# A change to a kernel

A Trainium2 kernel in raw Bass. Each change is traced through the code before it is run; then its result is given, and at the end why.

## The inputs

From the reference program:

~~~python
D_MODEL = 1024
BATCH = 1
SEQ = 1024
DEPTH = 2
N_MIXERS = 2
N_ATTN_LAYERS = (DEPTH + 1) // 2
N_POOL_LAYERS = DEPTH // 2
N_HEADS = 8
HEAD_DIM = D_MODEL // (2 * N_HEADS)
V_DIM = 2 * HEAD_DIM
QK_WIDTH = 2 * N_HEADS * HEAD_DIM
ROT_DIM = HEAD_DIM // 4
ROPE_THETA = 500000.0
Q_BLOCK = 128
SUBLN_EPS = 1e-5
POOL_WINDOWS = (2, 4, 8, 16)
N_POOL_GROUPS = len(POOL_WINDOWS)
POOL_GROUP_DIM = D_MODEL // N_POOL_GROUPS
N_GROUPS = 4
EXPERTS_PER_GROUP = 8
N_EXPERTS = N_GROUPS * EXPERTS_PER_GROUP
TOP_K = 2
D_EXPERT = D_MODEL // 2
MOE_BLOCK = 128
ROUTER_BIAS_SCALE = 0.01
DEEPNORM_ALPHA = (2 * DEPTH) ** 0.25
DEEPNORM_BETA = (8 * DEPTH) ** -0.25
LN_EPS = 1e-5
CHUNK = 64
EPS = 1e-6
ROPE_THETA_2 = 10000.0
RET_HEADS = 4
RET_HEAD_DIM = 64
RET_WIDTH = RET_HEADS * RET_HEAD_DIM
MLA_HEADS = 8
MLA_NOPE = 64
MLA_ROPE = 32
MLA_V = 64
MLA_WIDTH = MLA_HEADS * MLA_V
MLA_Q_RANK = 256
MLA_KV_RANK = 128
GLA_HEADS = 4
GLA_DK = 32
GLA_DV = 64
GLA_KWIDTH = GLA_HEADS * GLA_DK
def setup_inputs(seed=0):
    out = dict(first_inputs(seed))
    for name, value in second_inputs(seed + 1).items():
        if name != "x":
            out[name + "_2"] = value
    return out
def setup_inputs(seed=0):
    import zlib
    import numpy as np
    out = dict(_drawn_inputs(seed))
    spreads = {}
    factors = {'attn_lk1': 3.566,
     'attn_lq2': 4.2,
     'attn_sub_g': 4.379,
     'pool_scale': 6.112,
     'moe_b_grp_router': 6.973,
     'moe_b_exp_router': 5.045,
     'norm_w_2': 6.9,
     'ada_b_2': 2.87,
     'mla_q_norm_2': 8.0,
     'w_uq_2': 2.723,
     'mla_kv_norm_2': 8.0,
     'gla_b_g2_2': 8.0,
     'gla_norm_2': 8.0,
     'final_norm_2': 2.874}
    for name, (base, spread) in spreads.items():
        noise = np.random.default_rng([zlib.crc32(name.encode()), seed]).standard_normal(out[name].shape)
        drawn = base * np.exp(spread * noise) if base else spread * noise
        out[name] = jnp.asarray(drawn.astype(out[name].dtype))
    for name, factor in factors.items():
        out[name] = (out[name] * factor).astype(out[name].dtype)
    return out
~~~

## The kernel

This version passes the check below. Parts that the changes do not touch are left out, as marked.

~~~python
import math
from contextlib import ExitStack
import numpy as np
import concourse.bass as bass
from concourse import mybir
F32 = mybir.dt.float32
I32 = mybir.dt.int32
ALU = mybir.AluOpType
ACT = mybir.ActivationFunctionType
AX = mybir.AxisListType
P = 128
SEQ = 1024
D = 1024
TILES = SEQ // P
KC = D // P
HALF = 512
# ... lines 17 to 22 left out
ALPHA = 4 ** 0.25
# ... lines 24 to 34 left out
RH, RD = 4, 64
# ... lines 36 to 40 left out
COLS = {}
# ... lines 42 to 47 left out
NCHUNK = 6
CW = IN_COLS // NCHUNK
def constant_parts():
# ... lines 51 to 71 left out
    scale = RD ** -0.5
# ... lines 73 to 83 left out
class Phase:
# ... lines 85 to 90 left out
    def sb(self, name, shape, dt=F32):
        return self.stack.enter_context(self.nc.sbuf_tensor(f"{self.name}_{name}", shape, dt))
    def ps(self, name, shape):
        return self.stack.enter_context(self.nc.psum_tensor(f"{self.name}_{name}", shape, F32))
    def sem(self, name):
        s = self.nc.alloc_semaphore(f"{self.name}_{name}")
        self.sems.append(s)
        return s
# ... lines 99 to 103 left out
class Chain:
    def __init__(self, eng, sem, base=0):
        self.eng, self.sem, self.base, self.n = eng, sem, base, 0
    def __call__(self, ins):
        self.n += 1
        ins.then_inc(self.sem, 1)
        return ins
    def wait(self):
        self.eng.wait_ge(self.sem, self.base + self.n)
def rows(ap, i):
    return ap[i * P:(i + 1) * P, :] if isinstance(i, int) else ap[bass.ds(i * P, P), :]
# ... lines 115 to 118 left out
def settle(eng):
    eng.sem_inc(SETTLED[-1], 1)
def phase_qkv(nc, K, x, w_qkv, qkv, y=None):
    with Phase(nc, "qkv") as ph:
        w = ph.sb("w", [P, KC, QKV])
        xin = ph.sb("x", [P, D])
        xT = ph.sb("xT", [P, KC, P])
# ... lines 126 to 128 left out
        acc = ph.ps("acc", [P, NCHUNK, HALF])
        w_in = [ph.sem(f"w_in{c}") for c in range(NCHUNK)]
        x_in, tp_ready, xT_ready = (ph.sem(n) for n in ("x_in", "tp_ready", "xT_ready"))
        acc_ready, row_ready, stored, rope = (ph.sem(n) for n in ("acc_ready", "row_ready", "stored", "rope"))
        rot_done, zero_set, zeroed = ph.sem("rot_done"), ph.sem("zero_set"), ph.sem("zeroed")
        zero = ph.sb("zero", [P, D])
        with nc.Block() as block:
            @block.sync
            def _(sp):
# ... lines 138 to 144 left out
                def store(i):
                    sp.wait_ge(rot_done, i + 1)
                    sp.dma_start(rows(qkv, i), row[:, :]).then_inc(stored, 16)
# ... lines 148 to 156 left out
            def _(pool):
                pool.memset(zero[:, :], 0.0).then_inc(zero_set, 1)
# ... lines 159 to 208 left out
def phase_attention(nc, K, name, q, k, v, out, maps, dk, dv, mask, scale, lam_parts=None, sub_g=None):
# ... lines 210 to 214 left out
    with Phase(nc, name) as ph:
# ... lines 216 to 224 left out
        qk_in, v_in, tp_ready, tp_copied, s_ready, exp_done, bias_ready, a_ready, o_ready, o_done, stored, own = (
# ... lines 226 to 228 left out
        if diff:
# ... lines 230 to 235 left out
            ms, rstd, half = (ph.sb(n, [P, TILES]) for n in ("ms", "rstd", "half"))
            l_in, l_sum, l_exp, ms_ready, rstd_ready, normed = (
                ph.sem(n) for n in ("l_in", "l_sum", "l_exp", "ms_ready", "rstd_ready", "normed"))
            out_ready = normed
        with nc.Block() as block:
            @block.sync
            def _(sp):
# ... lines 243 to 245 left out
                def store(h):
                    if diff:
                        sp.wait_ge(normed, h + 1)
                    else:
                        sp.wait_ge(o_done, TILES * h + TILES + 2)
                    sp.dma_start(out(h), o_sb[:, :, :]).then_inc(stored, 16)
# ... lines 252 to 311 left out
            def _(act):
# ... lines 313 to 318 left out
                with act.Fori(0, HEADS) as h:
# ... lines 320 to 325 left out
                    def exps(i):
                        n = (i + 1) * P
                        for m in range(maps):
                            u = i * maps + m
                            act.wait_ge(bias_ready, U * h + u + 1)
                            act.activation(prob[:, i % 2, m, 0:n], s_ps[:, u % 2, 0:n], ACT.Exp, bias=bias[:, u:u + 1],
                                           scale=scale, accum_out=total[:, u:u + 1]).then_inc(exp_done, 1)
# ... lines 333 to 343 left out
            def _(dve):
# ... lines 345 to 362 left out
                dve.sem_inc(stored, 16)
                with dve.Fori(0, HEADS) as h:
                    ch = Chain(dve, own, per_head * h + first)
                    def biases(i):
                        n = (i + 1) * P
                        for m in range(maps):
# ... lines 369 to 372 left out
                            ch(dve.reduce_max(mx[:, u:u + 1], s_ps[:, u % 2, 0:n], axis=AX.X))
                            ch.wait()
                            dve.tensor_scalar(bias[:, u:u + 1], mx[:, u:u + 1], -scale, None, ALU.mult).then_inc(bias_ready, 1)
                    def combine(i):
# ... lines 377 to 380 left out
                        if diff:
# ... lines 382 to 386 left out
                            dve.scalar_tensor_tensor(prob[:, i % 2, 0, 0:n], prob[:, i % 2, 0, 0:n], inv[:, u:u + 1],
                                                     prob[:, i % 2, 1, 0:n], ALU.mult, ALU.subtract).then_inc(a_ready, 1)
                    def evacuate(i):
                        dve.wait_ge(o_ready, TILES * h + i + 1)
                        if i == 0:
                            dve.wait_ge(stored, 16 * h + 16)
# ... lines 393 to 406 left out
                    if diff:
# ... lines 408 to 410 left out
                        ch(dve.reduce_sum(ms[:, :], sq[:, :, :], axis=AX.X))
                        ch.wait()
                        dve.tensor_scalar(ms[:, :], ms[:, :], 1.0 / dv, LN_EPS, ALU.mult, ALU.add).then_inc(ms_ready, 1)
                        dve.wait_ge(rstd_ready, h + 2)
                        ch(dve.tensor_tensor(o_sb[:, :, :], o_sb[:, :, :], rstd[:, :].unsqueeze(2).to_broadcast([P, TILES, dv]), ALU.mult))
                        ch.wait()
                        dve.tensor_tensor(o_sb[:, :, :], o_sb[:, :, :], gsub[:, :].unsqueeze(1).to_broadcast([P, TILES, dv]),
                                          ALU.mult).then_inc(normed, 1)
                    assert ch.n == per_head, ch.n
            if diff:
                @block.gpsimd
                def _(pool):
                    pool.memset(half[:, :], -0.5).then_inc(rstd_ready, 1)
                    pool.wait_ge(rstd_ready, 1)
                    with pool.Fori(0, HEADS) as h:
                        pool.wait_ge(ms_ready, h + 1)
                        pool.tensor_tensor(rstd[:, :], ms[:, :], half[:, :], ALU.pow).then_inc(rstd_ready, 1)
def with_constants(nc, stack, consts, body):
    parts = constant_parts()
    width = sum(a.shape[1] for a in parts.values())
    held = stack.enter_context(nc.sbuf_tensor("constants", [P, width], F32))
    K, at = {}, 0
    for name, a in parts.items():
        K[name] = held[:, at:at + a.shape[1]]
        at += a.shape[1]
    SETTLED.append(nc.alloc_semaphore("settled"))
    with Phase(nc, "load") as ph:
        loaded = ph.sem("loaded")
        with nc.Block() as block:
            @block.sync
            def _(sp):
                sp.dma_start(held[:, :], consts).then_inc(loaded, 16)
                sp.wait_ge(loaded, 16)
    body(K)
def diff_attention(nc, K, qkv, lam_parts, sub_g, mix):
    def heads(base, width, ap=None):
# ... lines 447 to 452 stand in the diff
    ch.wait()
    settle(dve)
    ch(dve.bn_aggr(mv[:, :], stats[:, :, :]))
    ch.wait()
    dve.tensor_scalar(mv[:, 1:2], mv[:, 1:2], LN_EPS, None, ALU.add).then_inc(ms_ready, 1)
def phase_out_norm(nc, K, name, mix, w_out, h_in, g, b, w_gr, b_gr, w_er, b_er, h_out, logits):
    NL = GROUPS + EXPERTS
    with Phase(nc, name) as ph:
        w = ph.sb("w", [P, KC, D])
        wr = ph.sb("wr", [P, KC, NL])
        br = ph.sb("br", [P, NL])
        gb = ph.sb("gb", [P, 2, D])
        xin, res, r, hn = (ph.sb(n, [P, D]) for n in ("x", "res", "r", "hn"))
        xT, hT = ph.sb("xT", [P, KC, P]), ph.sb("hT", [P, KC, P])
        stats, mv = ph.sb("stats", [P, 2, 6]), ph.sb("mv", [P, 2])
        rstd, half = ph.sb("rstd", [P, 1]), ph.sb("half", [P, 1])
        tp = ph.ps("tp", [P, 2, 4, P])
        acc = ph.ps("acc", [P, 2, HALF])
        lg = ph.ps("lg", [P, 1, HALF])
# ... lines 472 to 479 stand in the diff
                sp.dma_start(xin[:, :], mix[0:P, :]).then_inc(x_in, 16)
                for c in range(2):
                    load_columns(sp, w, w_out, c, HALF, w_in[c])
                sp.dma_start(res[:, :], h_in[0:P, :]).then_inc(res_in, 16)
                for n, row in enumerate((g, b)):
                    sp.dma_start(gb[:, n, :], row.partition_broadcast(P)).then_inc(small_in, 16)
                sp.dma_start(wr[:, :, 0:GROUPS], w_gr.rearrange("(k p) n -> p k n", p=P)).then_inc(small_in, 16)
                sp.dma_start(wr[:, :, GROUPS:NL], w_er.rearrange("(k p) n -> p k n", p=P)).then_inc(small_in, 16)
                sp.dma_start(br[:, 0:GROUPS], b_gr.partition_broadcast(P)).then_inc(small_in, 16)
                sp.dma_start(br[:, GROUPS:NL], b_er.partition_broadcast(P)).then_inc(small_in, 16)
                def turn(i, transposed):
                    sp.wait_ge(tp_ready, transposed)
                    sp.dma_start(xin[:, :], rows(mix, i + 1)).then_inc(x_in, 16)
                    sp.wait_ge(r_ready, 2 * i + 4)
                    sp.dma_start(res[:, :], rows(h_in, i + 1)).then_inc(res_in, 16)
                    sp.wait_ge(h_ready, i + 1)
                    sp.dma_start(rows(h_out, i), hn[:, :]).then_inc(stored, 16)
                turn(0, 2)
                with sp.Fori(1, TILES - 1) as i:
                    turn(i, 4 * i)
                sp.wait_ge(h_ready, TILES)
                sp.dma_start(rows(h_out, TILES - 1), hn[:, :]).then_inc(stored, 16)
                sp.wait_ge(stored, 16 * (TILES + 1))
            @block.tensor
            def _(pe):
                def transposes(src, n):
                    for bnk in range(2):
                        pe.wait_ge(tp_copied, 2 * n + bnk + 1)
# ... lines 508 to 538 stand in the diff
                act.sem_inc(tp_copied, 1)
                def copies(dst, n):
                    for bnk in range(2):
# ... lines 542 to 550 stand in the diff
                dve.sem_inc(r_ready, 1)
                dve.sem_inc(r_ready, 1)
                dve.sem_inc(lg_done, 1)
                dve.sem_inc(stored, 16)
                def norm(i, ch):
                    dve.wait_ge(res_in, 16 * i + 16)
                    for c in range(2):
                        s = slice(c * HALF, (c + 1) * HALF)
                        dve.wait_ge(acc_ready, 2 * i + c + 1)
# ... lines 560 to 589 stand in the diff
    with Phase(nc, name) as ph:
        def t3(n, w=EXPERTS):
            return ph.sb(n, [P, T, w])
        def t2(n, w=T):
            return ph.sb(n, [P, w])
        gmax, gsum, v1, v2, ex, w1, w2, ones_c = (t2(n) for n in ("gmax", "gsum", "v1", "v2", "ex", "w1", "w2", "pr"))
        ge, G4, rank4 = t3("ge", GROUPS), t3("G4", GROUPS), t3("rank4", GROUPS)
        em, em2, M1, M2, M, S, R, Q, q1, Dst, tmp = (t3(n) for n in (
            "em", "em2", "M1", "M2", "M", "S", "R", "Q", "q1", "Dst", "tmp"))
        S8 = t2("S8", EXPERTS)
        ones = ph.sb("ones", [P, P])
        cnt, nov, cum, ob, obe, zero = (t2(n, EXPERTS) for n in ("cnt", "nov", "cum", "ob", "obe", "zero"))
        d1, d2, s1, s2, b1, b2 = (t2(n) for n in ("d1", "d2", "s1", "s2", "b1", "b2"))
        A = ph.sb("A", [P, T, 2, P])
        B = ph.sb("B", [P, T, 2, BCOLS])
# ... lines 605 to 612 left out
        own, m_ready, ranked, exp_in, exp_out, ab_ready, tok_ready = (ph.sem(n) for n in (
            "own", "m_ready", "ranked", "exp_in", "exp_out", "ab_ready", "tok_ready"))
        with nc.Block() as block:
            @block.scalar
            def _(act):
                act.wait_ge(exp_in, 1)
                act.activation(ge[:, :, :], ge[:, :, :], ACT.Exp).then_inc(exp_out, 1)
                act.wait_ge(exp_in, 2)
                act.activation(ex[:, :], ex[:, :], ACT.Exp).then_inc(exp_out, 1)
            @block.tensor
            def _(pe):
                pe.wait_ge(m_ready, 1)
                nc.tensor.matmul(pr[:, :, :], K["before"], M[:, :, :], start=True, stop=False)
                nc.tensor.matmul(pr[:, :, :], ones[:, :], S[:, :, :], start=False, stop=True)
                nc.tensor.matmul(pc[:, :], ones[:, :], S8[:, :], start=True, stop=True).then_inc(ranked, 1)
                pe.wait_ge(ab_ready, 1)
                for t in range(T):
                    for c in range(2):
                        last = nc.tensor.matmul(pt[:, :], A[:, t, c, :], B[:, t, c, :], start=(t + c == 0),
                                                stop=(t == T - 1 and c == 1))
                last.then_inc(tok_ready, 1)
            @block.vector
            def _(dve):
                ch = Chain(dve, own)
# ... lines 637 to 643 left out
                def wide(a, w):
                    return a.unsqueeze(2).to_broadcast([P, T, w])
                def first_max(out, src, top, w, work, rev):
                    tt(work, src, wide(top, w), ALU.is_equal)
                    tt(work, work, rev, ALU.mult)
                    step(dve.reduce_max(w1[:, :], work, axis=AX.X))
# ... lines 650 to 655 left out
                revx = revs[:, :].unsqueeze(1).to_broadcast([P, T, EXPERTS])
                revg = revs[:, 0:GROUPS].unsqueeze(1).to_broadcast([P, T, GROUPS])
                gl, el = logits[:, :, 0:GROUPS], logits[:, :, GROUPS:NL]
                step(dve.reduce_max(gmax[:, :], gl, axis=AX.X))
                first_max(G4[:, :, :], gl, gmax[:, :], GROUPS, rank4[:, :, :], revg)
                dve.tensor_tensor(ge[:, :, :], gl, wide(gmax[:, :], GROUPS), ALU.subtract).then_inc(exp_in, 1)
                gx = G4[:, :, :].unsqueeze(3).to_broadcast([P, T, GROUPS, PER_GROUP])
# ... lines 663 to 669 left out
                step(dve.reduce_max(v1[:, :], em[:, :, :], axis=AX.X))
                first_max(M1[:, :, :], em[:, :, :], v1[:, :], EXPERTS, tmp[:, :, :], revx)
                step(dve.scalar_tensor_tensor(em2[:, :, :], M1[:, :, :], 3 * NEG, em[:, :, :], ALU.mult, ALU.add))
                step(dve.reduce_max(v2[:, :], em2[:, :, :], axis=AX.X))
# ... lines 674 to 737 left out
def phase_experts(nc, K, name, h, w_gate, w_up, w_down, tok_i, blk_i, pairs_i, y):
    FC = DE // P
    with Phase(nc, name) as ph:
        wg, wu = ph.sb("wg", [P, 2, KC, DE]), ph.sb("wu", [P, 2, KC, DE])
        wd = ph.sb("wd", [P, 2, FC, D])
        idx = ph.sb("idx", [P, 2, 1], I32)
        xg = ph.sb("xg", [P, 2, D])
        xT = ph.sb("xT", [P, KC, P])
        sg, hh = ph.sb("sg", [P, DE]), ph.sb("hh", [P, DE])
        hT = ph.sb("hT", [P, FC, P])
# ... lines 748 to 754 left out
        x_in, idx_ready, tp_ready, xT_ready, g_ready, gu_ready, silu_done, h_ready, hp_ready, hT_ready = (
            ph.sem(n) for n in ("x_in", "idx_ready", "tp_ready", "xT_ready", "g_ready", "gu_ready", "silu_done",
                                "h_ready", "hp_ready", "hT_ready"))
        y_ready, y_done = ph.sem("y_ready"), ph.sem("y_done")
        stored = [ph.sem(f"stored{u}") for u in range(2)]
        def pairs(eng):
            return eng.value_load(pairs_i[0:1, 0:1], min_val=EXPERTS // 2, max_val=BLOCKS // 2)
        with nc.Block() as block:
            @block.sync
            def _(sp):
                n = pairs(sp)
                with sp.Fori(0, n) as p:
                    for u in range(2):
                        b = 2 * p + u
                        e = sp.value_load(blk_i[0:1, bass.ds(b, 1)], min_val=0, max_val=EXPERTS - 1)
                        sp.wait_ge(gu_ready, b + 1)
                        for src, dst in ((w_gate, wg), (w_up, wu)):
                            sp.dma_start(dst[:, u, :, :], src[bass.ds(e, 1), :, :].rearrange("o (k p) n -> p (o k) n", p=P)).then_inc(gu_in[u], 16)
                        sp.wait_ge(y_ready, 2 * b + 2)
                        sp.dma_start(wd[:, u, :, :], w_down[bass.ds(e, 1), :, :].rearrange("o (k p) n -> p (o k) n", p=P)).then_inc(d_in[u], 16)
            @block.gpsimd
            def _(pool):
                n = pairs(pool)
                def gather(b, u):
                    pool.tensor_copy(idx[:, u, :], tok_i[:, bass.ds(b, 1)] if not isinstance(b, int) else tok_i[:, b:b + 1]).then_inc(idx_ready, 1)
                    pool.wait_ge(idx_ready, b + 1)
                    settle(pool)
                    pool.indirect_dma_start(out=xg[:, u, :], out_offset=None, in_=h,
                                            in_offset=bass.IndirectOffsetOnAxis(ap=idx[:, u, :], axis=0)).then_inc(x_in, 16)
                gather(0, 0)
                with pool.Fori(0, n) as p:
                    for u in range(2):
                        b = 2 * p + u
                        pool.wait_ge(tp_ready, 2 * b + 2)
                        gather(b + 1, 1 - u)
                pool.wait_ge(x_in, n * 32 + 16)
                settle(pool)
            @block.tensor
            def _(pe):
                n = pairs(pe)
                def transposes(b, u):
                    pe.wait_ge(x_in, 16 * b + 16)
                    for bnk in range(2):
                        for k in range(4):
                            last = nc.tensor.transpose(tp[:, bnk, k, :], xg[:, u, (4 * bnk + k) * P:(4 * bnk + k + 1) * P], K["ident"])
                        last.then_inc(tp_ready, 1)
                for _ in range(2):
                    pe.sem_inc(gu_ready, 1)
                    pe.sem_inc(y_ready, 2)
                transposes(0, 0)
                with pe.Fori(0, n) as p:
                    for u in range(2):
# ... lines 807 to 809 left out
                        pe.wait_ge(h_ready, b + 1)
                        for k in range(KC):
                            last = nc.tensor.matmul(gp[:, :], xT[:, k, :], wg[:, u, k, :], start=(k == 0), stop=(k == KC - 1))
                        last.then_inc(g_ready, 1)
                        for k in range(KC):
                            last = nc.tensor.matmul(up[:, :], xT[:, k, :], wu[:, u, k, :], start=(k == 0), stop=(k == KC - 1))
                        last.then_inc(gu_ready, 1)
                        transposes(b + 1, 1 - u)
                        pe.wait_ge(h_ready, b + 2)
# ... lines 819 to 823 left out
                        for c in range(2):
                            pe.wait_ge(y_done, 2 * b + c + 1)
                            for k in range(FC):
                                last = nc.tensor.matmul(yp[:, c, :], hT[:, k, :], wd[:, u, k, c * HALF:(c + 1) * HALF],
# ... lines 828 to 830 left out
            def _(act):
                n = pairs(act)
                for u in range(2):
                    act.sem_inc(stored[u], 16)
                def copies(b):
                    for bnk in range(2):
                        act.wait_ge(tp_ready, 2 * b + bnk + 1)
                        act.copy(xT[:, 4 * bnk:4 * bnk + 4, :], tp[:, bnk, :, :]).then_inc(xT_ready, 1)
                copies(0)
                with act.Fori(0, n) as p:
                    for u in range(2):
                        b = 2 * p + u
                        act.wait_ge(g_ready, b + 1)
                        act.wait_ge(h_ready, b + 1)
                        act.activation(sg[:, :], gp[:, :], ACT.Silu).then_inc(silu_done, 1)
                        copies(b + 1)
                        act.wait_ge(y_done, 2 * b + 4)
                        act.dma_start(y[bass.ds(b * P, P), :], ysb[:, u, :]).then_inc(stored[u], 16)
                for u in range(2):
                    act.wait_ge(stored[u], n * 16 + 16)
                    settle(act)
            @block.vector
            def _(dve):
                n = pairs(dve)
                dve.sem_inc(h_ready, 1)
                dve.sem_inc(y_done, 2)
                with dve.Fori(0, n) as p:
                    for u in range(2):
                        b = 2 * p + u
                        dve.wait_ge(silu_done, b + 1)
                        dve.wait_ge(gu_ready, b + 3)
                        dve.tensor_tensor(hh[:, :], sg[:, :], up[:, :], ALU.mult).then_inc(h_ready, 1)
                        dve.wait_ge(hp_ready, b + 1)
                        dve.tensor_copy(hT[:, :, :], hp[:, :, :]).then_inc(hT_ready, 1)
                        dve.wait_ge(stored[u], 16 * p + 16)
                        for c in range(2):
                            dve.wait_ge(y_ready, 2 * b + c + 5)
                            dve.tensor_copy(ysb[:, u, c * HALF:(c + 1) * HALF], yp[:, c, :]).then_inc(y_done, 1)
# ... lines 869 to 944 stand in the diff
    CG = PG // P
    with Phase(nc, "pool") as ph:
        w = ph.sb("w", [P, KC, D])
        wg = ph.sb("wg", [P, NG, CG, PG])
        lsb = ph.sb("ls", [P, D])
        xin = ph.sb("x", [P, D])
        hT = ph.sb("hT", [P, KC, SEQ])
        u = ph.sb("u", [P, PADW + SEQ])
        s = ph.sb("s", [P, 2, PADW + SEQ])
        pT = ph.sb("pT", [P, CG, SEQ])
        ysb = ph.sb("y", [P, TILES, PG])
        tp = ph.ps("tp", [P, 2, 4, P])
        up = ph.ps("up", [P, 2, HALF])
        yp = ph.ps("yp", [P, 2, HALF])
        w_in_s, small_in, x_in, tp_ready, tp_copied, u_ready, u_copied, p_ready, y_ready, y_done, stored, own, padded = (
            ph.sem(n) for n in ("w_in", "small_in", "x_in", "tp_ready", "tp_copied", "u_ready", "u_copied", "p_ready",
                                "y_ready", "y_done", "stored", "own", "padded"))
        with nc.Block() as block:
            @block.sync
            def _(sp):
                sp.dma_start(xin[:, :], h[0:P, :]).then_inc(x_in, 16)
                for k in range(KC):
                    sp.dma_start(w[:, k, :], w_in[k * P:(k + 1) * P, :]).then_inc(w_in_s, 16)
                for g in range(NG):
                    sp.dma_start(wg[:, g, :, :], w_grp[g].rearrange("(k p) n -> p k n", p=P)).then_inc(small_in, 16)
                sp.dma_start(lsb[:, :], ls.partition_broadcast(P)).then_inc(small_in, 16)
                with sp.Fori(0, TILES - 1) as i:
                    sp.wait_ge(tp_ready, 2 * i + 2)
                    sp.dma_start(xin[:, :], rows(h, i + 1)).then_inc(x_in, 16)
                for g in range(NG):
                    sp.wait_ge(y_done, 2 + TILES // 2 * (g + 1))
                    sp.dma_start(mix[:, g * PG:(g + 1) * PG].rearrange("(t p) c -> p t c", p=P), ysb[:, :, :]).then_inc(stored, 16)
                sp.wait_ge(stored, 16 * NG)
            @block.tensor
            def _(pe):
                with pe.Fori(0, TILES) as i:
                    pe.wait_ge(x_in, 16 * i + 16)
                    for b in range(2):
                        pe.wait_ge(tp_copied, 2 * i + b + 1)
                        for k in range(4):
                            last = nc.tensor.transpose(tp[:, b, k, :], xin[:, (4 * b + k) * P:(4 * b + k + 1) * P], K["ident"])
                        last.then_inc(tp_ready, 1)
                pe.wait_ge(w_in_s, 16 * KC)
                pe.wait_ge(small_in, 16 * (NG + 1))
                pe.wait_ge(tp_copied, 2 + 2 * TILES)
                def channels(ct):
                    for c in range(2):
                        pe.wait_ge(u_copied, 2 * ct + c + 1)
                        for k in range(KC):
                            last = nc.tensor.matmul(up[:, c, :], w[:, k, ct * P:(ct + 1) * P], hT[:, k, c * HALF:(c + 1) * HALF],
# ... lines 995 to 1015 left out
            def _(act):
                act.sem_inc(tp_copied, 2)
                act.sem_inc(u_copied, 2)
                with act.Fori(0, TILES) as i:
                    for b in range(2):
                        act.wait_ge(tp_ready, 2 * i + b + 1)
                        act.activation(hT[:, 4 * b:4 * b + 4, bass.ds(i * P, P)], tp[:, b, :, :], ACT.Copy).then_inc(tp_copied, 1)
                act.wait_ge(padded, 1)
                for ct in range(KC):
                    if ct > 0:
                        act.wait_ge(p_ready, ct)
                    for c in range(2):
                        act.wait_ge(u_ready, 2 * ct + c + 1)
                        act.copy(u[:, PADW + c * HALF:PADW + (c + 1) * HALF], up[:, c, :]).then_inc(u_copied, 1)
# ... lines 1030 to 1066 left out
def phase_modulation(nc, K, name, c, ada_w, ada_b, norm_w, mod):
    with Phase(nc, name) as ph:
# ... lines 1069 to 1073 left out
        acc = ph.ps("acc", [P, NCHUNK, HALF])
        w_in, c_in, b_in, c_ready, c_act, acc_ready, own = (ph.sem(n) for n in (
# ... lines 1076 to 1078 left out
            def _(sp):
                with nc.allow_non_contiguous_dma(reason="one column of c"):
                    sp.dma_start(cs[:, :], c.rearrange("o (k p) -> p (o k)", p=P)).then_inc(c_in, 16)
                for k in range(KC):
                    sp.dma_start(w[:, k, :], ada_w[k * P:(k + 1) * P, :]).then_inc(w_in, 16)
                sp.dma_start(bb[:, :], ada_b.partition_broadcast(P)).then_inc(b_in, 16)
                sp.dma_start(nw[:, :], norm_w.partition_broadcast(P)).then_inc(b_in, 16)
                sp.wait_ge(w_in, 16 * KC)
            @block.scalar
            def _(act):
                act.wait_ge(c_in, 16)
                act.activation(cs[:, :], cs[:, :], ACT.Silu).then_inc(c_act, 1)
                act.wait_ge(c_act, 1)
                act.copy(cb[:, :, :], cs[:, :].unsqueeze(2).to_broadcast([P, KC, P])).then_inc(c_ready, 1)
            @block.tensor
            def _(pe):
                pe.wait_ge(c_ready, 1)
                for k in range(KC):
                    pe.wait_ge(w_in, 16 * KC)
                    for n in range(NCHUNK):
                        last = nc.tensor.matmul(acc[:, n, :], cb[:, k, :], w[:, k, n * HALF:(n + 1) * HALF],
                                                start=(k == 0), stop=(k == KC - 1))
                last.then_inc(acc_ready, 1)
# ... lines 1102 to 1116 left out
def phase_angles(nc, K, positions, tabs):
# ... lines 1118 to 1122 left out
    with Phase(nc, "angles") as ph:
# ... lines 1124 to 1127 left out
        p_in, own, r_ready, t_ready = (ph.sem(n) for n in ("p_in", "own", "r_ready", "t_ready"))
        with nc.Block() as block:
            @block.sync
            def _(sp):
                with nc.allow_non_contiguous_dma(reason="1024 positions"):
                    sp.dma_start(pi[:, :], positions.rearrange("o (t p) -> p (o t)", p=P)).then_inc(p_in, 16)
# ... lines 1134 to 1158 left out
            def _(act):
                for n in range(2):
                    act.wait_ge(r_ready, n + 1)
                    act.activation(tabs[:, n, :, :], r[:, :, :], ACT.Sin).then_inc(t_ready, 1)
def phase_project(nc, K, name, x, w_in, q_norm, w_uq, kv_norm, w_ukv, mod, tabs, proj, mq, mk, mkv):
    AB = 3
    with Phase(nc, name) as ph:
# ... lines 1166 to 1168 left out
        xin, h = ph.sb("x", [P, D]), ph.sb("h", [P, D])
        ss, rstd, half = ph.sb("ss", [P, 2]), ph.sb("rstd", [P, 1]), ph.sb("half", [P, 2])
        hT = ph.sb("hT", [P, KC, P])
# ... lines 1172 to 1179 left out
        acc = ph.ps("acc", [P, AB, HALF])
# ... lines 1181 to 1189 left out
        col = {n: row[:, a:b] for n, (a, b) in COLS.items()}
        with nc.Block() as block:
            @block.sync
            def _(sp):
# ... lines 1194 to 1200 left out
                def load(i):
                    sp.wait_ge(h_ready, i)
                    sp.dma_start(xin[:, :], rows(x, i)).then_inc(x_in, 16)
# ... lines 1204 to 1253 left out
                def transposes(i):
                    pe.wait_ge(h_ready, i + 1)
                    for b in range(2):
                        pe.wait_ge(tp_copied, 2 * i + b + 1)
                        for k in range(4):
                            last = nc.tensor.transpose(tp[:, b, k, :], h[:, (4 * b + k) * P:(4 * b + k + 1) * P], K["ident"])
                        last.then_inc(tp_ready, 1)
# ... lines 1261 to 1287 left out
                def tile(i, first=False, last=False):
                    pe.wait_ge(tp_copied, 2 * i + 4)
                    chunks(i, range(NCHUNK - 1))
                    if not last:
                        transposes(i + 1)
                    if not first:
                        latent_transposes(i - 1)
                    chunks(i, [NCHUNK - 1])
                    if not first:
                        latents(i - 1)
# ... lines 1298 to 1334 left out
                def tile(i, first=False, last=False, squares=True):
                    act.wait_ge(row_stored, 16 * i + 16)
                    row_chunks(i, range(NCHUNK - 1))
                    if not first:
                        latents_transposed(i - 1)
                    row_chunks(i, [NCHUNK - 1])
                    if not last:
                        transposed(i + 1)
                    if squares:
                        square(i + 2)
                    if not first:
                        latent_chunks(i - 1)
# ... lines 1347 to 1427 left out
def phase_mix_out(nc, K, name, proj, mla_o, x, w_g2, b_g2, gla_norm, w_out, mod, final_norm, out):
    final = final_norm is not None
    with Phase(nc, name) as ph:
# ... lines 1431 to 1453 left out
        ms, rs, half = ph.sb("ms", [P, 8]), ph.sb("rs", [P, 8]), ph.sb("half", [P, 8])
# ... lines 1455 to 1462 left out
        u0, u1, op, acc = (ph.ps(n, [P, HALF]) for n in ("u0", "u1", "op", "acc"))
# ... lines 1464 to 1469 left out
        col = {n: row[:, a:b] for n, (a, b) in COLS.items()}
        scale_g = GDK ** -0.5
        with nc.Block() as block:
            @block.sync
            def _(sp):
# ... lines 1475 to 1481 left out
                def store(i):
                    sp.wait_ge(S["xn_ready"], i + 1)
                    sp.dma_start(rows(out, i), xn[:, :]).then_inc(S["stored"], 16)
# ... lines 1485 to 1541 left out
            def _(pe):
# ... lines 1543 to 1568 left out
                def project(i, c):
                    pe.wait_ge(S["x_part"], 2 * i + c + 1)
                    for k in range(KC):
                        last = M(acc[:, :], mT[:, k, :], w[:, k, c * HALF:(c + 1) * HALF], start=(k == 0), stop=(k == KC - 1))
                    last.then_inc(S["acc_ready"], 1)
# ... lines 1574 to 1622 left out
            def _(act):
                def copies(i):
                    act.wait_ge(S["t_ready"], 2 * i + 1)
                    act.copy(rT[:, :, :], tA[:, 0:2, :])
                    for h in range(2):
                        r = slice(RD * h, RD * h + RD)
                        last = act.copy(rkT[r, h::2, :], tA[r, 2:4, :])
                    last.then_inc(S["t_copied"], 1)
                    act.wait_ge(S["t_ready"], 2 * i + 2)
                    act.copy(gT[:, :, :], tB[:, 0:2, :]).then_inc(S["t_copied"], 1)
                    act.copy(ggT[:, :], tB[0:GRANK, 2, :]).then_inc(S["t_copied"], 1)
# ... lines 1634 to 1637 left out
                def gates(i):
# ... lines 1639 to 1654 left out
                act.sem_inc(S["stored"], 16)
# ... lines 1656 to 1699 left out
                    ch = Chain(dve, S["own"], n_tile * i + 1)
# ... lines 1701 to 1759 left out
                    dve.tensor_scalar(ms[:, :], ms[:, :], 1.0 / 64, RMS_EPS, ALU.mult, ALU.add).then_inc(S["ms_ready"], 1)
# ... lines 1761 to 1784 left out
def program(nc, A, consts, out):
# ... lines 1786 to 1791 left out
    with ExitStack() as stack:
# ... lines 1793 to 1795 left out
        gates, dest_i = held("gates", [P, 2, TILES]), held("dest_i", [P, 2, TILES], I32)
# ... lines 1797 to 1848 left out
~~~

## The check

Each version is built for the chip and then run in the instruction-level simulator with its race detector on. The run must end, and the outputs must be finite and agree with the reference within bounds. A version can fail by a data race, a semaphore race, a deadlock, NaN or inf, wrong values, a read of memory that it has not written, or a refusal by the build. The simulator fills memory that was never written with NaN and refuses most reads of bytes that still belong to an earlier tile.

## Change 1, to the kernel above

~~~diff
--- before.py
+++ after.py
@@ -447,6 +447,11 @@
         return lambda h: (ap if ap is not None else qkv)[:, bass.ds(h * width + base, width)].rearrange("(t p) c -> p t c", p=P)
     phase_attention(nc, K, "diff", heads(0, VD), heads(D, VD), heads(2 * D, VD), heads(0, VD, mix), 2, HD, VD,
                     K["causal"], HD ** -0.5, lam_parts, sub_g)
+def affine(dve, ch, r, mv, gb, rstd, rstd_ready, i, out, h_ready):
+    ch(dve.scalar_tensor_tensor(out[:, :], r[:, :], mv[:, 0:1], gb[:, 0, :], ALU.subtract, ALU.mult))
+    ch.wait()
+    dve.wait_ge(rstd_ready, i + 2)
+    dve.scalar_tensor_tensor(out[:, :], out[:, :], rstd[:, 0:1], gb[:, 1, :], ALU.mult, ALU.add).then_inc(h_ready, 1)
 def layer_norm_steps(dve, ch, r, stats, mv, ms_ready):
     for c in range(2):
         ch(dve.bn_stats(stats[:, c, :], r[:, c * HALF:(c + 1) * HALF]))
@@ -472,8 +477,8 @@
         w_in = [ph.sem(f"w_in{c}") for c in range(2)]
         small_in, x_in, res_in, tp_ready, tp_copied, acc_ready, r_ready = (ph.sem(n) for n in (
             "small_in", "x_in", "res_in", "tp_ready", "tp_copied", "acc_ready", "r_ready"))
-        ms_ready, rstd_ready, h_scaled, h_ready, lg_ready, lg_done, stored, own, gown = (ph.sem(n) for n in (
-            "ms_ready", "rstd_ready", "h_scaled", "h_ready", "lg_ready", "lg_done", "stored", "own", "gown"))
+        ms_ready, rstd_ready, h_ready, lg_ready, lg_done, stored, own = (ph.sem(n) for n in (
+            "ms_ready", "rstd_ready", "h_ready", "lg_ready", "lg_done", "stored", "own"))
         with nc.Block() as block:
             @block.sync
             def _(sp):
@@ -508,31 +513,43 @@
                         for k in range(4):
                             last = nc.tensor.transpose(tp[:, bnk, k, :], src[:, (4 * bnk + k) * P:(4 * bnk + k + 1) * P], K["ident"])
                         last.then_inc(tp_ready, 1)
-                def project(i, n):
-                    pe.wait_ge(x_in, 16 * i + 16)
-                    transposes(xin, n)
-                    pe.wait_ge(tp_copied, 2 * n + 4)
-                    for c in range(2):
-                        pe.wait_ge(w_in[c], 16)
-                        pe.wait_ge(r_ready, 2 * i + c + 1)
-                        for k in range(KC):
-                            last = nc.tensor.matmul(acc[:, c, :], xT[:, k, :], w[:, k, c * HALF:(c + 1) * HALF],
-                                                    start=(k == 0), stop=(k == KC - 1))
-                        last.then_inc(acc_ready, 1)
-                def route(i, n):
-                    pe.wait_ge(h_ready, i + 1)
-                    transposes(hn, n)
-                    pe.wait_ge(small_in, 16 * 6)
-                    pe.wait_ge(tp_copied, 2 * n + 4)
+                def product(i, c):
+                    pe.wait_ge(w_in[c], 16)
+                    pe.wait_ge(r_ready, 2 * i + c + 1)
+                    for k in range(KC):
+                        last = nc.tensor.matmul(acc[:, c, :], xT[:, k, :], w[:, k, c * HALF:(c + 1) * HALF],
+                                                start=(k == 0), stop=(k == KC - 1))
+                    last.then_inc(acc_ready, 1)
+                def route(i, copied):
+                    pe.wait_ge(tp_copied, copied)
                     pe.wait_ge(lg_done, i + 1)
                     for k in range(KC):
                         last = nc.tensor.matmul(lg[:, 0, 0:NL], hT[:, k, :], wr[:, k, :], start=(k == 0), stop=(k == KC - 1))
                     last.then_inc(lg_ready, 1)
-                project(0, 0)
-                with pe.Fori(1, TILES) as i:
-                    project(i, 2 * i - 1)
-                    route(i - 1, 2 * i)
-                route(TILES - 1, 2 * TILES - 1)
+                def tile(i, last=False):
+                    pe.wait_ge(tp_copied, 4 * i + 2)
+                    product(i, 0)
+                    pe.wait_ge(h_ready, i)
+                    transposes(hn, 2 * i)
+                    product(i, 1)
+                    if not last:
+                        pe.wait_ge(x_in, 16 * i + 32)
+                        transposes(xin, 2 * i + 1)
+                    route(i - 1, 4 * i + 4)
+                pe.wait_ge(x_in, 16)
+                transposes(xin, 0)
+                pe.wait_ge(tp_copied, 4)
+                product(0, 0)
+                product(0, 1)
+                pe.wait_ge(x_in, 32)
+                transposes(xin, 1)
+                pe.wait_ge(small_in, 16 * 6)
+                with pe.Fori(1, TILES - 1) as i:
+                    tile(i)
+                tile(TILES - 1, last=True)
+                pe.wait_ge(h_ready, TILES)
+                transposes(hn, 2 * TILES - 1)
+                route(TILES - 1, 4 * TILES + 2)
             @block.scalar
             def _(act):
                 act.sem_inc(tp_copied, 1)
@@ -542,9 +559,11 @@
                         act.wait_ge(tp_ready, 2 * n + bnk + 1)
                         act.copy(dst[:, 4 * bnk:4 * bnk + 4, :], tp[:, bnk, :, :]).then_inc(tp_copied, 1)
                 copies(xT, 0)
-                with act.Fori(1, TILES) as i:
-                    copies(xT, 2 * i - 1)
+                copies(xT, 1)
+                with act.Fori(1, TILES - 1) as i:
                     copies(hT, 2 * i)
+                    copies(xT, 2 * i + 1)
+                copies(hT, 2 * TILES - 2)
                 copies(hT, 2 * TILES - 1)
             @block.vector
             def _(dve):
@@ -560,30 +579,26 @@
                         dve.scalar_tensor_tensor(r[:, s], res[:, s], ALPHA, acc[:, c, :], ALU.mult, ALU.add).then_inc(r_ready, 1)
                     dve.wait_ge(r_ready, 2 * i + 4)
                     layer_norm_steps(dve, ch, r, stats, mv, ms_ready)
-                    dve.wait_ge(rstd_ready, i + 2)
                     dve.wait_ge(stored, 16 * i + 16)
-                    dve.tensor_scalar(hn[:, :], r[:, :], mv[:, 0:1], rstd[:, 0:1], ALU.subtract, ALU.mult).then_inc(h_scaled, 1)
+                    if not isinstance(i, int):
+                        dve.wait_ge(tp_ready, 4 * i + 2)
+                    affine(dve, ch, r, mv, gb, rstd, rstd_ready, i, hn, h_ready)
                 def put_logits(i):
                     dve.wait_ge(lg_ready, i + 1)
-                    dve.wait_ge(small_in, 16 * 6)
                     dve.tensor_tensor(logits[:, bass.ds(i, 1), :], lg[:, 0:1, 0:NL], br[:, :].unsqueeze(1), ALU.add).then_inc(lg_done, 1)
+                dve.wait_ge(small_in, 16 * 6)
                 norm(0, Chain(dve, own))
                 with dve.Fori(1, TILES) as i:
+                    norm(i, Chain(dve, own, 4 * i))
                     put_logits(i - 1)
-                    norm(i, Chain(dve, own, 3 * i))
                 put_logits(TILES - 1)
             @block.gpsimd
             def _(pool):
                 pool.memset(half[:, :], -0.5).then_inc(rstd_ready, 1)
                 pool.wait_ge(rstd_ready, 1)
-                pool.wait_ge(small_in, 16 * 6)
                 with pool.Fori(0, TILES) as i:
                     pool.wait_ge(ms_ready, i + 1)
                     pool.tensor_tensor(rstd[:, :], mv[:, 1:2], half[:, :], ALU.pow).then_inc(rstd_ready, 1)
-                    pool.wait_ge(h_scaled, i + 1)
-                    pool.tensor_tensor(hn[:, :], hn[:, :], gb[:, 0, :], ALU.mult).then_inc(gown, 1)
-                    pool.wait_ge(gown, i + 1)
-                    pool.tensor_tensor(hn[:, :], hn[:, :], gb[:, 1, :], ALU.add).then_inc(h_ready, 1)
 def phase_route(nc, K, name, logits, gates, dest_i, tok_i, blk_i, pairs_i):
     T = TILES
     NL = GROUPS + EXPERTS
@@ -869,76 +884,89 @@
 def phase_combine(nc, K, name, h, y, gates, dest_i, g, b, out):
     with Phase(nc, name) as ph:
         gb = ph.sb("gb", [P, 2, D])
-        idx = ph.sb("idx", [P, 2, 1], I32)
-        gt = ph.sb("gt", [P, 2])
-        hin = ph.sb("h", [P, D])
-        yin = ph.sb("y", [P, 2, D])
-        r, hn = ph.sb("r", [P, D]), ph.sb("hn", [P, D])
-        stats, mv = ph.sb("stats", [P, 2, 6]), ph.sb("mv", [P, 2])
-        rstd, half = ph.sb("rstd", [P, 1]), ph.sb("half", [P, 1])
-        small_in, h_in, y_in, idx_ready, used, ms_ready, rstd_ready, h_scaled, h_ready, stored, own, gown = (
-            ph.sem(n) for n in ("small_in", "h_in", "y_in", "idx_ready", "used", "ms_ready", "rstd_ready",
-                                "h_scaled", "h_ready", "stored", "own", "gown"))
+        idx = ph.sb("idx", [P, 2, 2, 1], I32)
+        hin, r, hn = ph.sb("h", [P, 2, D]), ph.sb("r", [P, 2, D]), ph.sb("hn", [P, 2, D])
+        yin = ph.sb("y", [P, 2, 2, D])
+        stats, mv = ph.sb("stats", [P, 2, 2, 6]), ph.sb("mv", [P, 2, 2])
+        rstd, half = ph.sb("rstd", [P, 2, 1]), ph.sb("half", [P, 1])
+        small_in, idx_ready, scaled, used, ms_ready, rstd_ready, h_ready, own = (
+            ph.sem(n) for n in ("small_in", "idx_ready", "scaled", "used", "ms_ready", "rstd_ready", "h_ready", "own"))
+        h_in, y_in, stored = ([ph.sem(f"{n}{u}") for u in range(2)] for n in ("h_in", "y_in", "stored"))
+        PAIRS = TILES // 2
         with nc.Block() as block:
             @block.sync
             def _(sp):
+                def load(i, u):
+                    sp.dma_start(hin[:, u, :], rows(h, i)).then_inc(h_in[u], 16)
+                def store(i, u):
+                    sp.wait_ge(h_ready, i + 1)
+                    sp.dma_start(rows(out, i), hn[:, u, :]).then_inc(stored[u], 16)
+                load(0, 0)
+                load(1, 1)
                 for n, row in enumerate((g, b)):
                     sp.dma_start(gb[:, n, :], row.partition_broadcast(P)).then_inc(small_in, 16)
-                sp.dma_start(hin[:, :], h[0:P, :]).then_inc(h_in, 16)
-                with sp.Fori(0, TILES - 1) as i:
-                    sp.wait_ge(used, i + 1)
-                    sp.dma_start(hin[:, :], rows(h, i + 1)).then_inc(h_in, 16)
-                    sp.wait_ge(h_ready, i + 1)
-                    sp.dma_start(rows(out, i), hn[:, :]).then_inc(stored, 16)
-                sp.wait_ge(h_ready, TILES)
-                sp.dma_start(rows(out, TILES - 1), hn[:, :]).then_inc(stored, 16)
-                sp.wait_ge(stored, 16 * (TILES + 1))
+                with sp.Fori(0, PAIRS - 1) as p:
+                    for u in range(2):
+                        i = 2 * p + u
+                        sp.wait_ge(scaled, i + 1)
+                        load(i + 2, u)
+                        store(i, u)
+                for u in range(2):
+                    store(TILES - 2 + u, u)
+                for u in range(2):
+                    sp.wait_ge(stored[u], 16 * (PAIRS + 1))
             @block.gpsimd
             def _(pool):
                 pool.memset(half[:, :], -0.5).then_inc(rstd_ready, 1)
                 pool.wait_ge(rstd_ready, 1)
-                pool.wait_ge(small_in, 32)
-                def gather(i):
+                def gather(i, u):
                     col = slice(i, i + 1) if isinstance(i, int) else bass.ds(i, 1)
+                    pool.tensor_copy(idx[:, u, :, :], dest_i[:, :, col]).then_inc(idx_ready, 1)
+                    pool.wait_ge(idx_ready, i + 1)
+                    settle(pool)
                     for c in range(2):
-                        pool.tensor_copy(idx[:, c, :], dest_i[:, c, col]).then_inc(idx_ready, 1)
-                        pool.wait_ge(idx_ready, 2 * i + c + 1)
-                        settle(pool)
-                        pool.indirect_dma_start(out=yin[:, c, :], out_offset=None, in_=y,
-                                                in_offset=bass.IndirectOffsetOnAxis(ap=idx[:, c, :], axis=0)).then_inc(y_in, 16)
-                def affine(i):
+                        pool.indirect_dma_start(out=yin[:, u, c, :], out_offset=None, in_=y,
+                                                in_offset=bass.IndirectOffsetOnAxis(ap=idx[:, u, c, :], axis=0)).then_inc(y_in[u], 16)
+                def power(i, u):
                     pool.wait_ge(ms_ready, i + 1)
-                    pool.tensor_tensor(rstd[:, :], mv[:, 1:2], half[:, :], ALU.pow).then_inc(rstd_ready, 1)
-                    pool.wait_ge(h_scaled, i + 1)
-                    pool.tensor_tensor(hn[:, :], hn[:, :], gb[:, 0, :], ALU.mult).then_inc(gown, 1)
-                    pool.wait_ge(gown, i + 1)
-                    pool.tensor_tensor(hn[:, :], hn[:, :], gb[:, 1, :], ALU.add).then_inc(h_ready, 1)
-                gather(0)
-                with pool.Fori(0, TILES - 1) as i:
-                    pool.wait_ge(used, i + 1)
-                    gather(i + 1)
-                    affine(i)
-                affine(TILES - 1)
+                    pool.tensor_tensor(rstd[:, u, :], mv[:, u, 1:2], half[:, :], ALU.pow).then_inc(rstd_ready, 1)
+                gather(0, 0)
+                gather(1, 1)
+                with pool.Fori(0, PAIRS - 1) as p:
+                    for u in range(2):
+                        i = 2 * p + u
+                        power(i, u)
+                        pool.wait_ge(used, i + 1)
+                        gather(i + 2, u)
+                for u in range(2):
+                    power(TILES - 2 + u, u)
+            @block.scalar
+            def _(act):
+                with act.Fori(0, PAIRS) as p:
+                    for u in range(2):
+                        i = 2 * p + u
+                        act.wait_ge(h_in[u], 16 * p + 16)
+                        act.wait_ge(h_ready, i + 1)
+                        act.activation(r[:, u, :], hin[:, u, :], ACT.Copy, scale=ALPHA).then_inc(scaled, 1)
             @block.vector
             def _(dve):
-                dve.sem_inc(stored, 16)
-                with dve.Fori(0, TILES) as i:
-                    ch = Chain(dve, own, 6 * i)
-                    ch(dve.tensor_copy(gt[:, :].unsqueeze(2), gates[:, :, bass.ds(i, 1)]))
-                    dve.wait_ge(h_in, 16 * i + 16)
-                    ch(dve.tensor_scalar(r[:, :], hin[:, :], ALPHA, None, ALU.mult))
-                    ch.wait()
-                    dve.wait_ge(y_in, 32 * i + 32)
-                    ch(dve.scalar_tensor_tensor(r[:, :], yin[:, 0, :], gt[:, 0:1], r[:, :], ALU.mult, ALU.add))
-                    ch.wait()
-                    dve.scalar_tensor_tensor(r[:, :], yin[:, 1, :], gt[:, 1:2], r[:, :], ALU.mult, ALU.add).then_inc(used, 1)
-                    dve.wait_ge(used, i + 1)
-                    layer_norm_steps(dve, ch, r, stats, mv, ms_ready)
-                    dve.wait_ge(rstd_ready, i + 2)
-                    dve.wait_ge(stored, 16 * i + 16)
-                    dve.tensor_scalar(hn[:, :], r[:, :], mv[:, 0:1], rstd[:, 0:1], ALU.subtract, ALU.mult).then_inc(h_scaled, 1)
-                    dve.wait_ge(h_scaled, i + 1)
-                    settle(dve)
+                dve.wait_ge(small_in, 32)
+                for u in range(2):
+                    dve.sem_inc(stored[u], 16)
+                with dve.Fori(0, PAIRS) as p:
+                    for u in range(2):
+                        i = 2 * p + u
+                        ch = Chain(dve, own, 5 * i)
+                        dve.wait_ge(scaled, i + 1)
+                        dve.wait_ge(y_in[u], 32 * p + 32)
+                        ch(dve.scalar_tensor_tensor(r[:, u, :], yin[:, u, 0, :], gates[:, 0, bass.ds(i, 1)], r[:, u, :], ALU.mult, ALU.add))
+                        ch.wait()
+                        dve.scalar_tensor_tensor(r[:, u, :], yin[:, u, 1, :], gates[:, 1, bass.ds(i, 1)], r[:, u, :],
+                                                 ALU.mult, ALU.add).then_inc(used, 1)
+                        dve.wait_ge(used, i + 1)
+                        layer_norm_steps(dve, ch, r[:, u], stats[:, u], mv[:, u], ms_ready)
+                        dve.wait_ge(stored[u], 16 * p + 16)
+                        affine(dve, ch, r[:, u], mv[:, u], gb, rstd[:, u], rstd_ready, i, hn[:, u], h_ready)
 def phase_pool(nc, K, h, w_in, w_grp, ls, mix):
     PADW = 16
     NG = len(POOL_WINDOWS)
~~~

### Trace

1. Hunks in order.
   - New helper `affine`: two DVE ops; touches `r`, `mv`, `gb`, `rstd`, `out`; one chain step, a wait on `rstd_ready`, an increment of `h_ready`.
   - `phase_out_norm` semaphores: `h_scaled` and `gown` go.
   - PE of `phase_out_norm`: `product`, `route`, `tile` replace `project`/`route`; new numbering of transposes in `tp`, new waits on `tp_copied`.
   - ACT: copies reordered to xT, xT, (hT, xT) pairs, hT, hT.
   - DVE: new `tp_ready` wait, `affine`, `norm` before `put_logits`, chain base `4 * i`.
   - Pool: only the power remains.
   - `phase_combine`: two slots for `idx`, `hin`, `r`, `hn`, `yin`, `stats`, `mv`, `rstd`; per-slot `h_in`, `y_in`, `stored`; a new ACT block scales `hin` into `r`.

2. `affine`, operands. The ops are `scalar_tensor_tensor` with a [P,1] scalar from `mv` or `rstd` and SBUF tensors. All start at partition 0, so the Trainium skill's hazard of inputs in different quadrants does not arise. The second op reads `out` written by the first, and `ch.wait()` stands between them. The formula (r−mean)·g, then ·rstd + b, is the layer norm. Legal and equal in value.

3. Transpose numbering in `phase_out_norm`. PE order is xin0 n=0, xin1 n=1, then for i=1..6 hn(i−1) n=2i and xin(i+1) n=2i+1, then hn6 n=14 and hn7 n=15. ACT copies: xT 0, xT 1, hT 2i, xT 2i+1, hT 14, hT 15. The two orders agree, 16 turns each. `tp_copied` starts at 2 from two `act.sem_inc(tp_copied, 1)` lines, so it is 2n+4 after copy n.

4. Waits on `tp_copied`. Before `product(0, 0)` it needs 4: copy 0 done. `tile(1)` waits for 4i+2=6: copy 1 done, so xT holds tile 1. `route(0, 8)`: copy 2 done, so hT holds tile 0. Middle, i=4: 18 = copy 7 = xin4, `route(3, 20)` = copy 8 = hn3. Last, i=7: 30 = copy 13, `route(6, 32)` = copy 14, final `route(7, 34)` = copy 15. All match.

5. Does ACT overwrite xT while matmuls read it? Copy 2i+1 waits for a `tp_ready` raised by transposes issued after `product(i, 1)`; the skill says matmuls complete in program order, so those reads are over. hT: copy 2i follows transposes issued after `route(i-2)`. Closed.

6. xin reloading. `turn(0, 2)` loads tile 1 once n=0 is done; `turn(i, 4 * i)` waits for n=2i−1, which is xin of tile i. i=1: 4, i=6: 24 = n=11. PE waits `16 * i + 32` for tile i+1, produced by `turn(i)`. These agree.

7. hn overwrite by `norm(i)`: it waits `stored` 16i+16, and `tp_ready` 4i+2, which is n=2i, the transpose of hn(i−1). For i=7: 30 = n=14. Both readers are covered, and the `isinstance` test drops the wait only for tile 0, where nothing earlier exists.

8. Could the new DVE order stall out_norm? `norm(i)` needs `acc_ready` 2i+2 from `product(i, 1)`, which needs `r_ready` 2i+2 (2 initial plus 2i from earlier tiles) and, ahead of it on PE, `h_ready` i from `norm(i-1)`. `route(i-1)` needs `lg_done` i, met by the initial 1 and `put_logits(i-2)` of the previous trip. `put_logits(i-1)` follows `norm(i)` and needs `route(i-1)`, which itself needs copies and `lg_done` i. No cycle. The chain takes 3 steps from layer norm and 1 in `affine`: 4, matching `4 * i`.

9. `rstd` reuse in out_norm, now without `h_scaled`. Pool writes rstd for i+1 after `ms_ready` i+2. That DVE increment follows a wait on `acc_ready` 2i+4, whose matmuls follow transposes that waited `h_ready` i+1, raised by the op that reads rstd of tile i. Ordered across engines. DVE waits `small_in` 96 once before all norms, so `gb` and `br` are covered.

10. `phase_combine`, loads and gathers. SP loads tiles 0 and 1 into slots 0 and 1. Pool copies `dest_i` into `idx[:, u]`, waits `idx_ready` i+1, and issues two gathers into `yin[:, u, 0/1]`, each +16 on `y_in[u]`; DVE waits 32p+32, so both must land. Regathering waits `used` i+1. Reloading `hin` waits `scaled` i+1. Slots and counts agree.

11. The new ACT block is the next place:
   `act.wait_ge(h_in[u], 16 * p + 16)`
   `act.wait_ge(h_ready, i + 1)`
   `act.activation(r[:, u, :], hin[:, u, :], ACT.Copy, scale=ALPHA).then_inc(scaled, 1)`
   What raises `h_ready`? In this phase only the last op of `affine` does, called at the end of the DVE loop body. At p=0, u=0, i=0, ACT needs `h_ready` ≥ 1.

12. DVE at i=0: `dve.wait_ge(scaled, i + 1)` needs `scaled` ≥ 1, and `scaled` is raised only by the ACT activation above. DVE cannot reach `affine(…, 0, …)` before ACT runs, and ACT cannot run before `affine` of tile 0 finishes.

13. Is there a starting credit on `h_ready`? DVE's preamble waits `small_in` 32 and then does `dve.sem_inc(stored[u], 16)` for two slots. Pool's preamble raises only `rstd_ready`. SP and ACT have no increment outside their loops. `store(i, u)` waits `h_ready` i+1 to mean tile i is finished, which is the meaning with a zero start; a credit would contradict it. The whole body of the phase is printed in the diff, so no unseen line supplies one. Slot reuse of `r` at tile i concerns tile i−2, a count of i−1, whereas the line asks for i+1.

14. State when all stop: ACT at `h_ready` ≥ 1 with 0; DVE at `scaled` ≥ 1 with 0; SP at `scaled` ≥ 1; Pool, after both gathers, at `ms_ready` ≥ 1 in `power(0, 0)`. None can be released on any schedule.

15. Remaining places: the combine chain is 1+3+1=5 steps per tile, matching `5 * i`; `rstd` starts with one increment from the memset and `affine` waits i+2, consistent; `stored[u]` starts at 16 and ends at 16·5 = `16 * (PAIRS + 1)`. No separate fault appears there.

16. Weighing: out_norm holds in every order and count checked. In combine, ACT and DVE wait on each other at tile 0 with certainty, before any value is produced there. Nothing earlier in the printed changed code gives a race or refusal. The forecast is a hang.

Verdict before the run: it deadlocks (chance of passing: 2 in 100).

### Result

The version deadlocked.

~~~text
DeadlockException: Deadlock detected!
simulate(): machine quiescent with 7 timeline(s) still parked — deadlock:
  Core 0: DVE waits for ACT, ACT waits for DVE.
  The program has branches, so an instruction said to be still to come may never run.
  Core 0: DVE is stuck at I-9401 (FusedRegOps, just before kernel.py:962): combine0_scaled (Sem103) is 0 and must be >= 1. ACT I-2576 (Activation, kernel.py:950) would add 1, but ACT is stuck at it; 1 more instruction would add to it.
  Core 0: ACT is stuck at I-2576 (Activation, kernel.py:950): combine0_h_ready (Sem107) is 0 and must be >= 1. DVE I-2645 (TensorScalarPtr, kernel.py:454) would add 1, but comes 17 instructions after I-9401, where DVE is stuck; 1 more instruction would add to it.
  Core 0: PL is stuck at I-2516 (TensorTensor, kernel.py:932): combine0_ms_ready (Sem105) is 0 and must be >= 1. DVE I-2632 (TensorScalarPtr, kernel.py:462) would add 1, but comes 12 instructions after I-9401, where DVE is stuck; 1 more instruction would add to it.
  Core 0: SP is stuck at I-9391 (FusedRegOps, just before kernel.py:900): combine0_scaled (Sem103) is 0 and must be >= 1. ACT I-2576 (Activation, kernel.py:950) would add 1, but ACT is stuck at it; 1 more instruction would add to it.
  Core 0: PE is stuck at I-2695 (EventSemaphore): barrier_Pool_Activation_PE_DVE_SP_release (Sem97) is 0 and must be >= 1. PL I-2702 (EventSemaphore, just before kernel.py:102) would add 4, but comes 25 instructions after I-2516, where PL is stuck; 29 more instructions would add to it.
~~~

## Trying a fix

Steps 11 to 13 found this cycle: Sem103 `combine0_scaled` holds DVE and SP, Sem107 `combine0_h_ready` holds ACT, all at 0 for 1. `r` has two slots, so two credits on `h_ready` are missing, with `store` waiting two higher to keep its meaning.

~~~diff
--- before.py
+++ after.py
@@ -900,5 +900,5 @@
                     sp.dma_start(hin[:, u, :], rows(h, i)).then_inc(h_in[u], 16)
                 def store(i, u):
-                    sp.wait_ge(h_ready, i + 1)
+                    sp.wait_ge(h_ready, i + 3)
                     sp.dma_start(rows(out, i), hn[:, u, :]).then_inc(stored[u], 16)
                 load(0, 0)
@@ -954,4 +954,5 @@
                 for u in range(2):
                     dve.sem_inc(stored[u], 16)
+                dve.sem_inc(h_ready, 2)
                 with dve.Fori(0, PAIRS) as p:
                     for u in range(2):
~~~

ACT passes tiles 0 and 1 on the two credits; for later tiles `i + 1` means that tile i-2 has finished, so its slot of `r` is free. `store` needs `i + 3`, at most 10, and 2 + 8 increments give 10. The new credit precedes every other increment on DVE. The remaining risk is a fault in the rest of `phase_combine`, which never ran past tile 0, or in a later phase; its slots and counts agree. Chance of passing: 88 in 100.

The patched version passed the check.

The run confirms that the credit and the shifted `store` wait cure the fault, and that `phase_combine` passes in the simulator; it was not run on a chip. The change's two slots and its ACT block stay. One clause of the forecast is false: the credit does not precede "every other increment on DVE", since `dve.sem_inc(stored[u], 16)` runs twice before it; it precedes every other increment of `h_ready`. No other place needs mending.

## Why change 1 failed

The deciding rule, from the code and the message, is that a wait needs a reachable increment. Before the change DVE alone wrote and read `r`, and its closing `dve.wait_ge(h_scaled, i + 1)` kept it from starting the next tile early, so no other engine had to wait for the slot.

A chip would hang too: the Trainium skill's page on debugging hangs lists an unsatisfiable set of semaphore waits as a cause.

The trace in hindsight. The forecast of the trace was right. Steps 11 to 13 decided it: the ACT wait, its only producer behind `scaled`, and the absence of a credit; step 13 also gave the count i−1 that the slot reuse really needs. Step 14 matches the message for ACT, DVE, SP and Pool.

One passage of step 13 is too wide: before their loops SP also raises `h_in` and `small_in`, and Pool's first two gathers raise `idx_ready` and `y_in`. None of these is `h_ready`, so the step's conclusion stands.

Recounted: `tp_copied` 2n+4 (6, 18, 30 and 34 at n = 1, 7, 13, 15), `tp_ready` 4i+2, chains of 4 and 5, and `stored[u]` ending at 16·5.

The failing run ended in `combine0`, so it says nothing of the tiles after the first there. The pass of the patched version covers them, and the same out_norm lines.

To carry over. When a phase is split over two slots and a new engine block waits on the finish of a tile before feeding that same tile, evaluate each wait at the first trip: a slot-reuse wait two tiles back that is written as `i + 1` needs a credit of two, and every other waiter on that semaphore whose count was set without the credit must be raised by the same amount.
